# A change to a kernel

A Trainium2 kernel in Tile. Each change is traced through the code before it is run; then its result is given, and at the end why.

## The inputs

From the reference program:

~~~python
D_MODEL = 1024
BATCH = 1
SEQ = 512
DEPTH = 1
CHUNK = 64
D_MIX = D_MODEL
HEAD_DIM = 64
ATT_WIDTH = 3 * D_MIX // 8
ATT_HEADS = ATT_WIDTH // HEAD_DIM
ATT_PAST_CHUNKS = 8
ATT_BAND = (ATT_PAST_CHUNKS + 1) * CHUNK
REL_CLIP = 128
ML_WIDTH = 3 * D_MIX // 8
ML_HEADS = ML_WIDTH // HEAD_DIM
CONV_WIDTH = 4
GLA_WIDTH = D_MIX - ATT_WIDTH - ML_WIDTH
GLA_HEADS = 4
GLA_DV = GLA_WIDTH // GLA_HEADS
GLA_DK = GLA_DV // 2
GLA_KW = GLA_HEADS * GLA_DK
GLA_RANK = 16
GLA_TAU = 16.0
IN_SPLITS = (ATT_WIDTH, ATT_WIDTH, ATT_WIDTH, ATT_WIDTH,
             ML_WIDTH, ML_WIDTH, ML_WIDTH, ML_WIDTH, ML_HEADS, ML_HEADS, ML_WIDTH,
             GLA_KW, GLA_KW, GLA_WIDTH, GLA_RANK, GLA_WIDTH)
D_IN = sum(IN_SPLITS)
EPS = 1e-6
NEG = -1e30
MLA_HEADS = 8
QK_NOPE_DIM = 64
QK_ROPE_DIM = 32
QK_HEAD_DIM = QK_NOPE_DIM + QK_ROPE_DIM
V_HEAD_DIM = 64
Q_LORA_RANK = 256
KV_LORA_RANK = 128
ROPE_THETA = 10000.0
Q_BLOCK = 128
MLA_OUT = MLA_HEADS * V_HEAD_DIM
RWKV_HEADS = 8
def setup_inputs(seed=0):
    out = dict(first_inputs(seed))
    for name, value in second_inputs(seed + 1).items():
        if name != "x":
            out[name + "_2"] = value
    return out
def setup_inputs(seed=0):
    import zlib
    import numpy as np
    out = dict(_drawn_inputs(seed))
    spreads = {}
    factors = {'b_alpha': 2.772,
     'rel_bias': 7.004,
     'q_norm_g_2': 3.966,
     'kv_norm_g_2': 3.301,
     'mla_out_g_2': 4.472,
     'rwkv_w2_2': 8.0,
     'rwkv_a0_2': 4.002,
     'rwkv_a2_2': 4.034,
     'rwkv_k_k_2': 8.0,
     'rwkv_k_a_2': 5.991,
     'rwkv_gn_g_2': 6.605,
     'rwkv_gn_b_2': 7.302,
     'router_b_2': 3.964,
     'exp_b1_2': 8.0,
     'exp_b2_2': 6.427,
     'ln2_g_2': 2.809,
     'ln2_b_2': 2.863}
    for name, (base, spread) in spreads.items():
        noise = np.random.default_rng([zlib.crc32(name.encode()), seed]).standard_normal(out[name].shape)
        drawn = base * np.exp(spread * noise) if base else spread * noise
        out[name] = __import__('jax').numpy.asarray(drawn.astype(out[name].dtype))
    for name, factor in factors.items():
        out[name] = (out[name] * factor).astype(out[name].dtype)
    return out
~~~

## The kernel

This version passes the check below. Parts that the changes do not touch are left out, as marked.

~~~python
import numpy as np
from contextlib import ExitStack
from types import SimpleNamespace
import concourse.bass as bass
from concourse import mybir
F32 = mybir.dt.float32
F32R = mybir.dt.float32r
I32 = mybir.dt.int32
U32 = mybir.dt.uint32
U8 = mybir.dt.uint8
AF = mybir.ActivationFunctionType
OP = mybir.AluOpType
AX = mybir.AxisListType
PSUM = bass.MemoryType.PSUM
P = 128
S = 512
NT = S // P
NI = 2 * NT
D = 1024
KD = D // P
EPS = 1e-6
LN_EPS = 1e-5
GN_EPS = 64e-5
NEG = -1e30
E = 32
# ... lines 26 to 34 stand in the diff
PV = {}
_o = 0
for _n, _w in (("norm_g", 8), ("conv", 24), ("b_alpha", 1), ("bi", 1), ("bf", 1),
               ("mu", 14), ("w0", 4), ("a0", 4), ("k_k", 4), ("k_a", 4), ("r_k", 4), ("emb_g", 8), ("emb_b", 8),
               ("q_g", 2), ("kv_g", 1), ("c", 8), ("ab0", 8), ("ab1", 8), ("ab3", 8), ("ab4", 8), ("ln1_g", 8), ("ln1_b", 8)):
# ... lines 40 to 42 left out
RV = {}
_o = 0
for _n, _w in (("ml_g", 384), ("gla_g", 256), ("final_g", 1024), ("emb_g", 1024), ("emb_b", 1024),
               ("mla_g", 512), ("gn_g", 512), ("gn_b", 512), ("ln1_g", 1024), ("ln1_b", 1024), ("ln2_g", 1024),
               ("ln2_b", 1024), ("router_b", 32), ("ada_b", 6144)):
    RV[_n] = slice(_o, _o + _w)
    _o += _w
RV_N = _o
def constants():
# ... lines 52 to 58 left out
    gm.append(((t // LEVELS[-1] == u // LEVELS[-1]) & (t <= u)).astype(np.float32))
# ... lines 60 to 70 left out
    for n, sz in enumerate((16, 32)):
# ... lines 72 to 75 left out
    c["eye16"] = np.broadcast_to(np.eye(16, dtype=np.float32).reshape(1, 256), (P, 256)).copy()
# ... lines 77 to 85 left out
    c["places"] = np.broadcast_to(np.stack([np.array(PLACES), 32 * np.array(BLOCKS), np.where(e == 0, 2.0 ** 20, 0) - e]),
                                  (P, 3, E)).astype(np.float32)
    c["group"] = (i[:, None] // 32).astype(np.float32)
    c["invf"] = np.broadcast_to((10000.0 ** (-np.arange(0, 32, 2, dtype=np.float64) / 32)).astype(np.float32), (P, 16)).copy()
    return c
class K:
    def __init__(self, tc, nc, I, ctx):
        self.tc, self.nc, self.I, self.ctx = tc, nc, I, ctx
        self.uid = 0
    def pool(self, name, bufs=1, space=None, ctx=None, side=None):
        kw = {} if space is None else {"space": space}
        if side is not None:
            kw["side"] = side
        if space is not bass.MemoryType.DRAM:
            kw["reuse_waits"] = "tile"
        return (ctx or self.ctx).enter_context(self.tc.tile_pool(name=name, bufs=bufs, **kw))
    def t(self, pool, shape, dt=F32, tag=None, bufs=None):
        self.uid += 1
        kw = {}
        if tag is not None:
            kw["tag"] = tag
        if bufs is not None:
            kw["bufs"] = bufs
        return pool.tile(list(shape), dt, name=f"{tag or 't'}_{self.uid}", **kw)
    def unit(self, src, nk, n, parts=None, after=(), gain=None):
# ... lines 111 to 115 left out
        if gain is not None:
            nc.gpsimd.tensor_mul(r, r, gain)
        if parts is None:
# ... lines 119 to 121 left out
        with ExitStack() as order:
            for ins in after:
                order.enter_context(self.tc.issue_after(ins))
            nc.scalar.copy(hi, r)
            nc.vector.tensor_sub(lo, r, hi)
        return hi, lo
    def mm3(self, out, ah, al, bh, bl, first, last):
# ... lines 129 to 131 left out
        return mm(out, al, bh, start=False, stop=last)
    def rsqrt(self, out, x, n, scale, eps):
        self.nc.vector.tensor_scalar(out=out, in0=x, scalar1=scale, scalar2=eps, op0=OP.mult, op1=OP.add)
        return self.nc.gpsimd.tensor_tensor(out=out, in0=out, in1=self.mhalf[:, :n], op=OP.pow)
    def stream(self, ctx, usize, raw, hi, lo, side="right"):
# ... lines 137 to 142 left out
    nc, I = k.nc, k.I
# ... lines 144 to 157 left out
def transpose_split(k, psp, src, nk, hi, lo, scale=None, src_tag=None):
    nc = k.nc
    for kk in range(nk):
        ps = k.t(psp, [P, S], tag="ps")
        for t in range(NT):
            nc.tensor.transpose(ps[:, t * P:(t + 1) * P], src(t, kk), k.ident)
        evac_split(k, ps, hi[:, kk], lo[:, kk], None if scale is None else scale(kk))
def evac_split(k, ps, hi, lo, sc=None):
    nc = k.nc
    if sc is None:
        nc.scalar.copy(hi, ps)
        nc.vector.tensor_sub(lo, ps, hi)
    else:
        nc.scalar.activation(hi, ps, AF.Identity, scale=sc)
        nc.vector.scalar_tensor_tensor(out=lo, in0=ps, scalar=sc, in1=hi.bitcast(F32), op0=OP.mult, op1=OP.subtract)
def block1(k):
    nc, I, tc = k.nc, k.I, k.tc
    st = ExitStack()
    with st:
# ... lines 177 to 182 left out
        y = k.t(yp, [P, NT, D], tag="y")
        w = I["w_in"].rearrange("(k p) n -> p k n", p=P)
        body = ExitStack()
        with body:
# ... lines 187 to 189 left out
            with k.tc.tile_pool(name="x1", bufs=1) as xp:
                junk = k.t(xp, [P, D], tag="junk")
                x = k.t(xp, [P, NT, D], tag="x")
# ... lines 193 to 196 left out
                for t in range(NT):
                    nc.scalar.activation(junk, x[:, t], AF.Square, accum_out=ss[:, t:t + 1])
                    k.rsqrt(rs[:, t:t + 1], ss[:, t:t + 1], 1, 1.0 / D, EPS)
# ... lines 200 to 204 left out
            mod = Mod(k, k.pool("mod", 2, None, mctx, "right"), psb)
            def proj_T(c0, n, evac):
                run_all(proj_T_pieces(c0, n, evac))
            def proj_T_pieces(c0, n, evac):
# ... lines 209 to 211 left out
                for i, (uh, ul) in enumerate(us):
# ... lines 213 to 229 left out
            def proj_tok_pieces(c0, n, evac):
# ... lines 231 to 235 left out
                for i, (uh, ul) in enumerate(us):
# ... lines 237 to 260 left out
        b2 = Block2(k)
# ... lines 262 to 265 left out
        x = k.t(op, [P, NT, D], tag="xr")
        for t in range(NT):
            nc.scalar.dma_start(x[:, t], I["x"][t * P:(t + 1) * P])
        fg = bcast(k, op, "final_g", "fg")
# ... lines 270 to 286 left out
        def finish(ps, t, nh):
            ns = slice(nh * S, (nh + 1) * S)
            xt = x[:, t, ns]
# ... lines 290 to 292 left out
            nc.vector.tensor_mul(xt, xt, fg[:, ns])
            nc.vector.bn_stats(stats[t][:, nh], xt)
            if nh:
                b2.rows(t, x[:, t], stats[t], ss[:, t], ow)
# ... lines 297 to 300 left out
        for n, i in enumerate(order):
# ... lines 302 to 311 left out
        for t in range(NT):
            for i in order:
                product(pss[t], t, i, ur[i])
                if t > 1 and i == order[0]:
                    b2.inputs(t - 2, x[:, t - 2], ow, psp)
            finish(pss[t], t, 1)
        for t in (2, 3):
            b2.inputs(t, x[:, t], ow, psp)
    return b2
def silu2(k, pool, out, ps, n, tag):
    th = k.t(pool, [P, S], tag=tag)[:, :n]
    k.nc.scalar.activation(th, ps, AF.Tanh, scale=0.5)
    k.nc.vector.scalar_tensor_tensor(out=out, in0=th, scalar=1.0, in1=ps, op0=OP.add, op1=OP.mult)
def log_sigmoid(k, pool, out, x, n, rows, bias):
# ... lines 326 to 329 left out
    nc.scalar.activation(a, x, AF.Abs, bias=bias)
    nc.scalar.activation(a, a, AF.Exp, scale=-1.0)
    nc.scalar.activation(a, a, AF.Ln, bias=k.one[rows])
    nc.vector.tensor_scalar(out=m, in0=x, scalar1=bias, scalar2=0.0, op0=OP.add, op1=OP.min)
    nc.vector.tensor_sub(out, m, a)
def gla(k, proj_T, proj_tok, psp, y, ctx, more):
    nc, I = k.nc, k.I
# ... lines 337 to 345 left out
    with k.tc.tile_pool(name="glam", bufs=1) as mp:
# ... lines 347 to 488 left out
def mlstm(k, proj_T, proj_tok, psp, psb, y, mp, mw, more, step, early):
    nc, I = k.nc, k.I
    gctx = ExitStack()
    tp = k.pool("mlt", 1, None, gctx)
    gate = k.t(mp, [P, NT, 38], tag="gate")
    nc.gpsimd.memset(gate, 0.0)
    A = y[:, :, 384:768]
# ... lines 496 to 530 left out
    uT = k.t(mp, [P, NT, 38], tag="uT")
# ... lines 532 to 589 left out
    norm = head_norm(k, mw, num[:, :, :, 0:64], rden.rearrange("p t h -> p (t h)"), A, A, 6, gg)
# ... lines 591 to 597 left out
def attention_inputs(k, a, proj_T_pieces, proj_tok_pieces, ap):
    nc, I = k.nc, k.I
    qk = a.qk = k.t(ap, [P, 6, S], tag="qk")
    v = a.v = k.t(ap, [P, NT, 384], tag="v")
    bias = a.bias = k.t(ap, [P, 6, S], tag="bias")
# ... lines 603 to 617 left out
def attention(k, a, psp, y, aw, step):
    nc = k.nc
    qk, v, bias = a.qk, a.v, a.bias
# ... lines 621 to 638 left out
        st = SimpleNamespace()
# ... lines 640 to 652 left out
    ps = k.t(psp, [P, S], tag="ps")
# ... lines 654 to 697 left out
def bcast(k, pool, name, tag, n=None, off=0, bufs=None, eng=None):
    sl = RV[name]
    n = n or sl.stop - sl.start
    t = k.t(pool, [P, n], tag=tag, bufs=bufs)
    (eng or k.nc.scalar).dma_start(t, k.I["rv"][0:1, sl.start + off:sl.start + off + n].to_broadcast([P, n]))
    return t
# ... lines 704 to 712 left out
    nc, I = k.nc, k.I
# ... lines 714 to 736 left out
        nc.scalar.activation(k.cosn, n, AF.Sin, scale=-1.0, bias=half)
# ... lines 738 to 741 left out
        ps = k.t(psp, [P, S], tag="ps")
# ... lines 743 to 745 left out
class Mod:
# ... lines 747 to 751 left out
        nc.scalar.activation(self.act, c, AF.Tanh, scale=0.5)
# ... lines 753 to 764 left out
        v, kk = divmod(n, KD)
        self.raw.append(k.t(self.pool, [P, D], tag="mraw"))
# ... lines 767 to 780 left out
    def piece(self, v, kk):
# ... lines 782 to 792 left out
        ps = k.t(self.psp, [P, S], tag="ps")
# ... lines 794 to 799 left out
        if v == 5:
            sc, sh = k.modc[:, 2], k.modc[:, 3]
            nc.vector.scalar_tensor_tensor(out=sc, in0=self.cols[:, 2], scalar=1.0, in1=k.pv[:, PV["ab4"]], op0=OP.add, op1=OP.add)
            nc.vector.tensor_mul(sh, sc, k.pv[:, PV["ln1_b"]])
            nc.vector.tensor_mul(sc, sc, k.pv[:, PV["ln1_g"]])
# ... lines 805 to 808 left out
            rows = k.t(self.pool, [P, D], tag="mraw")[:32, :P]
            nc.vector.tensor_copy(rows, ps[:32, :P])
            nc.sync.dma_start(k.modd.rearrange("v (k p) -> (v k) p", p=P), rows)
MR = {n: i for i, n in enumerate(("gt1", "sh2", "sc2", "gt2", "ln1_g", "ln1_b", "emb_g", "emb_b"))}
def mod_rows(k, pool):
# ... lines 814 to 817 left out
    row = lambda sl: k.I["rv"][0, sl].rearrange("(p c) -> p c", p=P)
# ... lines 819 to 825 left out
    sc, sh, g, t = m[:, MR["sc2"]], m[:, MR["sh2"]], m[:, MR["ln1_g"]], b[:, 0]
    nc.vector.tensor_mul(t, m[:, MR["ln1_b"]], sc)
# ... lines 828 to 831 left out
def mod_row(k, pool, name, tag, lo=0, n=D, bufs=None, eng=None):
    t = k.t(pool, [P, n], tag=tag, bufs=bufs)
    v = MR[name]
    (eng or k.nc.scalar).dma_start(t, k.modr[v:v + 1, lo:lo + n].to_broadcast([P, n]))
    return t
def layer_stats(k, pool, x, eps):
    nc = k.nc
    st = k.t(pool, [P, 2, 6], tag="ln_st")
    for j in range(2):
        nc.vector.bn_stats(st[:, j], x[:, j * S:(j + 1) * S])
    mv = k.t(pool, [P, 2], tag="ln_mv")
# ... lines 843 to 849 left out
class Block2:
# ... lines 851 to 860 left out
    def rows(self, t, x, stats, ss, pool):
        k = self.k
        nc = k.nc
        mv = k.t(pool, [P, 2], tag="mv")
# ... lines 865 to 871 left out
        nc.scalar.activation(x, x, AF.Identity, scale=mv[:, 1:2], bias=e[:, 1:2])
        nc.sync.dma_start(self.xd[t * P:(t + 1) * P], x)
    def inputs(self, t, x, pool, psp):
        k = self.k
        nc = k.nc
        if t == 0:
            sc = self.sc = k.t(pool, [P, KD], tag="sc", bufs=1)
            sh = self.sh = k.t(pool, [P, KD], tag="sh", bufs=1)
            nc.vector.scalar_tensor_tensor(out=sc, in0=k.modc[:, 1], scalar=1.0, in1=k.pv[:, PV["emb_g"]], op0=OP.add, op1=OP.mult)
            nc.vector.scalar_tensor_tensor(out=sh, in0=k.modc[:, 1], scalar=1.0, in1=k.pv[:, PV["emb_b"]], op0=OP.add, op1=OP.mult)
            nc.vector.tensor_add(sh, sh, k.modc[:, 0])
        ts = slice(t * P, (t + 1) * P)
        for i in range(2):
            ks = slice(i * 4, i * 4 + 4)
            ps = k.t(psp, [P, S], tag="ps")
            for j in range(4):
                nc.tensor.transpose(ps[:, j * P:(j + 1) * P], x[:, (i * 4 + j) * P:(i * 4 + j + 1) * P], k.ident)
            p3 = ps.rearrange("p (a n) -> p a n", a=4)
            h = k.t(pool, [P, 4, P], tag="hT")
            if i:
                for j in range(4):
                    kk = i * 4 + j
                    nc.scalar.activation(h[:, j], p3[:, j], AF.Identity, scale=self.sc[:, kk:kk + 1], bias=self.sh[:, kk:kk + 1])
            else:
                b3 = lambda a: a[:, ks].unsqueeze(2).to_broadcast([P, 4, P])
                nc.vector.tensor_mul(h, p3, b3(self.sc))
                nc.vector.tensor_add(h, h, b3(self.sh))
            nc.scalar.copy(self.hh[:, ks, ts], h)
            nc.vector.tensor_sub(self.hl[:, ks, ts], h, self.hh[:, ks, ts])
# ... lines 901 to 945 left out
    def residual(self, ctx):
# ... lines 947 to 949 left out
        for nh in range(2):
            ns = slice(nh * S, (nh + 1) * S)
# ... lines 952 to 997 left out
        nc, I = k.nc, k.I
# ... lines 999 to 1033 left out
        k.nc.scalar.activation(out, ps, AF.Identity, scale=self.c["om"][:, f:f + 1])
        k.nc.vector.scalar_tensor_tensor(out=out[:, 1:], in0=ps[:, :S - 1], scalar=k.pv[:, PV["mu"]][:, f:f + 1],
                                         in1=out[:, 1:], op0=OP.mult, op1=OP.add)
    def lora(self):
# ... lines 1038 to 1047 left out
        sh = c["shift"] = k.t(self.rt, [P, 2], tag="shift", bufs=1)
# ... lines 1049 to 1054 left out
        pw, pg, pk = self.proj_T(416 + 1536, 416 + 1664, 416 + 512)
# ... lines 1056 to 1058 left out
        nc.scalar.activation(self.gd, self.gd, AF.Tanh, scale=0.5)
        nc.vector.tensor_scalar(out=self.gd, in0=self.gd, scalar1=0.5, scalar2=0.5, op0=OP.mult, op1=OP.add)
        return pk
    def feature(self, f, km, rm):
# ... lines 1063 to 1067 left out
        T = lambda tag: k.t(rt, [P, S], tag=tag, bufs=1)
        v3 = lambda a: a.rearrange("p (t n) -> p t n", t=NT)
        sq = T("sq")
        nc.scalar.activation(sq, km, AF.Square, scale=k.pv[:, PV["k_k"]][:, f:f + 1])
# ... lines 1072 to 1076 left out
        pw = ps_of()
        nc.tensor.matmul(pw, c["wa2"][0:64, fs], self.wa[0:64], start=True, stop=True)
        th = T("th")
        nc.scalar.activation(th, pw, AF.Tanh, scale=0.5, bias=c["half"][:, f:f + 1])
# ... lines 1081 to 1083 left out
        nc.scalar.activation(ta, pa, AF.Tanh, scale=0.5, bias=c["half"][:, 4 + f:5 + f])
# ... lines 1085 to 1095 left out
        nc.scalar.activation(pd, cs, AF.Exp, scale=-CC, bias=c["shift"][:, 0:1])
# ... lines 1097 to 1121 left out
        kk = T("kh")
# ... lines 1123 to 1132 left out
        ps = k.t(self.psp, [P, S], tag="ps")
# ... lines 1134 to 1177 left out
    def invert(self, f):
# ... lines 1179 to 1183 left out
        T = lambda t: slice(t * P, (t + 1) * P)
# ... lines 1185 to 1225 left out
        py = ps_of()
# ... lines 1227 to 1230 left out
    def chain(self, f):
# ... lines 1232 to 1238 left out
        T = lambda t: slice(t * P, (t + 1) * P)
# ... lines 1240 to 1245 left out
        for t in range(NT):
            mo = k.t(mp, [P, 2, 3, P], tag="mo")
# ... lines 1248 to 1252 left out
            if t % 2 == 0:
                A, B = self.gates(f, t)
            if t < NT - 1:
# ... lines 1256 to 1259 left out
                nc.scalar.copy(kt, ps[:, :2 * P].rearrange("p (a n) -> p a n", a=2))
            yield
            pr = ps_of()
            group = [(hw(a), mo[:, a, 1], q.vt[:, t, hw(a)]) for a in range(2)]
            if state is not None:
                group.append((slice(0, P), q.ar[:, 0, T(t)], state))
            summed(k, pr, group)
            R = k.t(self.rp, [P, P], tag=f"cb{f}")
            nc.scalar.copy(R, pr[:, :P])
# ... lines 1269 to 1276 left out
            if t < NT - 1:
# ... lines 1278 to 1282 left out
                if state is not None:
# ... lines 1284 to 1287 left out
            group = [(hw(a), mo[:, a, 2], q.vt[:, t, hw(a)]) for a in range(2)]
            if state is not None:
                group.append((slice(0, P), q.ar[:, 1, T(t)], state))
            summed(k, po, group + [(hw(a), mo[:, a, 0], SA[:, hw(a)]) for a in range(2)])
            nc.scalar.copy(o[:, t], po[:, :P])
# ... lines 1293 to 1303 left out
    def gates(self, f, t0):
# ... lines 1305 to 1308 left out
        A = k.t(self.mp, [P, 2, P], tag="gA")
        B = k.t(self.mp, [P, 2, P], tag="gB")
        h3 = lambda a: a.rearrange("p t (h d) -> p (t h) d", h=2)
        row = lambda n: c[n][:, fs].unsqueeze(1).to_broadcast([P, 2, P])
# ... lines 1313 to 1317 left out
        nc.vector.tensor_mul(h3(B), h3(q.vt[:, ts]),
                             q.bon[:, ts].rearrange("p t h -> p (t h)").unsqueeze(2).to_broadcast([P, 4, 64]))
        nc.vector.tensor_add(B, B, row("gn_b"))
        nc.vector.tensor_mul(B, pv, B)
        nc.vector.tensor_mul(A, pv, row("gn_g"))
        return A, B
    def group_norm(self, o, A, B):
# ... lines 1325 to 1331 left out
        H = [slice(h * 64, (h + 1) * 64) for h in range(2)]
        for h, hs in enumerate(H):
            nc.scalar.activation(sq, o[:, hs], AF.Square, bias=mean[:, h:h + 1], accum_out=var[:, h:h + 1])
        k.rsqrt(var, var, 2, 1.0 / 64, GN_EPS)
        for h, hs in enumerate(H):
            nc.vector.scalar_tensor_tensor(out=o[:, hs], in0=o[:, hs], scalar=mean[:, h:h + 1], in1=A[:, hs], op0=OP.add, op1=OP.mult)
        for h, hs in enumerate(H):
            nc.vector.scalar_tensor_tensor(out=o[:, hs], in0=o[:, hs], scalar=var[:, h:h + 1], in1=B[:, hs], op0=OP.mult, op1=OP.add)
    def mla_lat(self, lp):
        k = self.k
        nc, I = k.nc, k.I
# ... lines 1343 to 1345 left out
        for ch in range(2):
# ... lines 1347 to 1349 left out
            for i, (uh, ul) in enumerate(us):
# ... lines 1351 to 1358 left out
            for t2 in range(2):
                nc.scalar.copy(lat[:, 2 * t2:2 * t2 + 2, cs], pss[t2][:, :416].rearrange("p (a n) -> p a n", a=2))
        for t in range(NT):
            for j, (a, b) in enumerate(((0, 256), (256, 384))):
# ... lines 1363 to 1370 left out
    def mla_proj(self, ctx):
        k = self.k
        nc, I = k.nc, k.I
        self.mctx = ctx
        ap = self.ap = k.pool("mla", 1, None, ctx, "right")
        self.actx = ExitStack()
        aw = self.aw = k.pool("mlaw", 2, None, self.actx, "right")
        self.cp = k.pool("mlac", 2, None, self.actx, "right")
# ... lines 1379 to 1381 left out
        self.mg = bcast(k, ap, "mla_g", "mla_g")
# ... lines 1383 to 1389 left out
        for j, (a, b, op) in enumerate(((k.cosn, k.sinn, OP.subtract), (k.sinn, k.cosn, OP.add))):
# ... lines 1391 to 1394 left out
        ps = k.t(self.psp, [P, S], tag="ps")
# ... lines 1396 to 1401 left out
        for t in range(NT):
# ... lines 1403 to 1405 left out
            nc.scalar.copy(v[:, t], ps)
    def mla_heads(self, g):
        k = self.k
        nc, I = k.nc, k.I
# ... lines 1410 to 1413 left out
        ps = k.t(self.psp, [P, S], tag="ps")
        k.mm3(ps, uh[:, 0], ul[:, 0], qh[:, 2], ql[:, 2], True, True)
        for a in range(2):
            nc.scalar.copy(kT[0:64, a], ps[a * 64:(a + 1) * 64])
            nc.vector.tensor_copy(kT[64:128, a], k.cst[0:64])
        uh, ul = k.unit(I["w_uq"].rearrange("(k p) n -> p k n", p=P)[:, :, g * 256:(g + 1) * 256], 2, 256)
        for h in range(2):
# ... lines 1421 to 1424 left out
            nc.scalar.copy(qT[0:64, h], ps[0:64])
            nc.vector.tensor_mul(qT[64:128, h], ps[64:128], k.cst[64:128])
        return qT, kT
    def mla_attend(self):
# ... lines 1429 to 1433 left out
        def head(g, i, h, st):
# ... lines 1435 to 1451 left out
            nc.vector.tensor_mul(h3(o, 2), h3(st.po, 2), sums.unsqueeze(2).to_broadcast([P, 2, 64]))
# ... lines 1453 to 1458 left out
            k.rsqrt(rs, rs, 1, 1.0 / S, EPS)
# ... lines 1460 to 1462 left out
        yield from staggered([head(g, i, h, sts[g]) for g in range(4) for i in range(NT) for h in range(2)])
        yield from self.mla_out()
    def mla_out(self):
# ... lines 1466 to 1469 left out
        last = k.t(ap, [P, NT, S], F32R, tag="v")
        mix = [(hi[:, g], lo[:, g]) for g in range(3)] + [(last[:, 0], last[:, 1])]
# ... lines 1472 to 1475 left out
        wp = self.wp = k.pool("mlao", 1, None, self.mctx, "right")
        buf = k.t(ap, [P, NT, S], tag="mixm")
        for nh in range(2):
            ns = slice(nh * S, (nh + 1) * S)
            nc.sync.dma_start(buf[:, nh], k.modr[MR["gt1"]:MR["gt1"] + 1, ns].to_broadcast([P, S]))
        wo = k.I["w_o"].rearrange("(k p) n -> p k n", p=P)
        def units(k0, nh, parts):
            return [k.unit(wo[:, k0 + kk:k0 + kk + 1, nh * S:(nh + 1) * S], 1, S, pp and [a.unsqueeze(1) for a in pp],
                           gain=buf[:, nh:nh + 1] if k0 else None)
                    for kk, pp in enumerate(parts)]
# ... lines 1486 to 1488 left out
        for nh in range(2):
            ns = slice(nh * S, (nh + 1) * S)
            us = units(0, nh, own())
            for t in range(NT):
                ts = slice(t * P, (t + 1) * P)
                x = buf[:, 2 + t % 2]
                nc.sync.dma_start(x, self.base[ts, ns])
                ps = k.t(self.psp, [P, S], tag="ps")
                for kk, (uh, ul) in enumerate(us):
# ... lines 1498 to 1503 left out
                nc.sync.dma_start(self.base[ts, ns], x)
# ... lines 1505 to 1509 left out
        self.us.append(units(4, 1, [(last[:, 2], last[:, 3]), (hi[:, 0], hi[:, 1]), (hi[:, 2], lo[:, 0]), (lo[:, 1], lo[:, 2])]))
    def product(self, t, nh, ps):
        mh, ml = self.mixT[t]
        for kk, (uh, ul) in enumerate(self.us[nh]):
            last = self.k.mm3(ps, mh[:, kk], ml[:, kk], uh[:, 0], ul[:, 0], kk == 0, kk == 3)
        return last.ins
class Tail:
    def __init__(self, k):
        self.k = k
    def setup(self, ctx):
        k = self.k
        nc = k.nc
        mp = self.mp = k.pool("moe", 1, None, ctx, "right")
# ... lines 1523 to 1528 left out
        self.hd = k.t(dp, [S, D], tag="hd")
# ... lines 1530 to 1536 left out
    def ring(self, ctx):
        k = self.k
        k.usize = 2 * D
        if not hasattr(self, "rings"):
            self.rings = [k.pool("rawx", 1, None, ctx, "left")] * EARLY
        else:
            self.rings += [k.pool("rawy", 1, None, ctx, "left")] * (RING - EARLY)
# ... lines 1544 to 1547 left out
        self.k.nc.sync.dma_start(w if len(part.shape) == 2 else w.rearrange("p (h n) -> p h n", h=2), part)
        return w
    def mix_out(self, b):
        k = self.k
        nc, tc = k.nc, k.tc
# ... lines 1553 to 1564 stand in the diff
            self.first = k.t(b.po, [P, P], tag="po")
            def finish(t, nh, ps, r):
                ns = slice(nh * S, (nh + 1) * S)
                x = x3[t][:, ns]
                if nh == 0:
                    r.stats = k.t(pw, [P, 2, 6], tag="bn")
                    r.xT = k.t(pw, [P, KD, P], tag="xT")
                nc.vector.tensor_add(x, x, ps)
                pt = k.t(b.pa, [P, S], tag="pa")
                for j in range(4):
                    nc.tensor.transpose(pt[:, j * P:(j + 1) * P], x[:, j * P:(j + 1) * P], k.ident)
# ... lines 1576 to 1587 stand in the diff
            done = []
            for i in range(n + 4):
                if i < n:
                    ps = k.t(b.pb, [P, S], tag="pb")
                    done.append((ps, b.product(*divmod(i, 2), ps)))
                with tc.issue_after(done[-1][1]):
                    if 1 <= i <= n:
                        t, nh = divmod(i - 1, 2)
                        finish(t, nh, done[i - 1][0], rs[t])
                        if nh:
                            routes.append(self.route(t, rs[t], pw))
                    if i >= n:
                        routes.reverse()
                    routes = [g for g in routes if next(g, routes) is not routes]
            self.after = self.slots(pw, [0], self.first)
    def router(self, psp):
        k = self.k
        nc, I, p = k.nc, k.I, self.mp
        self.rw = k.t(p, [P, KD, E], tag="rws")
        ps = k.t(psp, [P, S], tag="ps")
        with ExitStack() as st:
            rw = k.t(k.pool("rwd", 1, None, st), [P, KD, E], tag="rw")
            nc.scalar.dma_start(rw, I["router_w"].rearrange("(k p) n -> p k n", p=P))
            nc.vector.tensor_mul(self.rw, rw, k.modc[:, 2].unsqueeze(2).to_broadcast([P, KD, E]))
            for kk in range(KD):
                nc.tensor.matmul(ps[:, :E], k.ones, self.rw[:, kk], start=kk == 0, stop=kk == KD - 1)
            for kk in range(KD):
                nc.tensor.matmul(ps[:, E:2 * E], k.modc[:, 3, kk:kk + 1].to_broadcast([P, P]), rw[:, kk], start=kk == 0, stop=kk == KD - 1)
        rb = bcast(k, p, "router_b", "rb")
# ... lines 1617 to 1620 left out
    def biases(self, ctx):
        k = self.k
        self.late = k.pool("late", 1, None, ctx, "right")
        self.b1 = k.t(self.late, [P, 2 * D], tag="b1")
        k.nc.gpsimd.memset(self.b1, 0.0)
        k.nc.scalar.dma_start(self.b1[0:E], k.I["b1"])
    def norm(self, t, r, pool):
        k = self.k
        nc = k.nc
# ... lines 1630 to 1648 stand in the diff
        yield
        pl = k.t(self.psp, [P, S], tag="ps")
        for kk in range(KD):
            nc.tensor.matmul(pl[:, :E], rt.xT[:, kk], self.rw[:, kk], start=kk == 0, stop=kk == KD - 1)
        L = k.t(pool, [P, E], tag="L")
        c = k.t(pool, [P, E], tag="c")
        nc.vector.scalar_tensor_tensor(out=c, in0=self.rsum, scalar=rt.mv[:, 2:3], in1=self.rb, op0=OP.mult, op1=OP.add)
        nc.vector.scalar_tensor_tensor(out=L, in0=pl[:, :E], scalar=rt.mv[:, 1:2], in1=c, op0=OP.mult, op1=OP.add)
# ... lines 1657 to 1674 left out
        nc.scalar.activation(g, v8[:, 0:TOPK], AF.Exp, bias=v8[:, 4:5], accum_out=gs)
        nc.scalar.copy(r.pos[:, t], pp[:, :E])
# ... lines 1677 to 1679 left out
        nc.vector.tensor_mul(tmp, oh, g.unsqueeze(2).to_broadcast([P, TOPK, E]))
# ... lines 1681 to 1684 left out
    def pick(self, pool, ps, e, tiles):
# ... lines 1686 to 1689 left out
        nc.vector.scalar_tensor_tensor(out=pick, in0=r.iota.unsqueeze(1).to_broadcast([P, n, P]), scalar=1.0,
                                       in1=r.pm[:, a:a + n, e:e + 1].to_broadcast([P, n, P]), op0=OP.add, op1=OP.is_equal)
        for i, t in enumerate(tiles):
            nc.tensor.matmul(ps, pick[:, i], r.val[:, t, e], start=t == 0, stop=t == NT - 1)
    def one_hot(self, t, pool):
        r = self.r
        oh = self.k.t(pool, [P, TOPK, E], tag="oh")
        self.k.nc.vector.tensor_tensor(out=oh, in0=r.iota[:, 0:E].unsqueeze(1).to_broadcast([P, TOPK, E]),
                                       in1=r.idf[:, t].unsqueeze(2).to_broadcast([P, TOPK, E]), op=OP.is_equal)
        return oh
    def route_setup(self, pool):
# ... lines 1701 to 1706 left out
        r.before = k.t(pool, [P, NT, E], tag="before")
# ... lines 1708 to 1711 left out
        r.slot = k.t(pool, [P, 2], tag="slot")
# ... lines 1713 to 1728 left out
        self.rows = k.t(pool, [P, E, 4], I32, tag="rows")
        self.gate = k.t(pool, [P, E, 4], tag="gate")
    def slots(self, pool, es, ps=None):
# ... lines 1732 to 1734 left out
        if ps is None:
            ps = k.t(self.psp, [P, S], tag="ps")
            for i, e in enumerate(es):
# ... lines 1738 to 1746 left out
        self.spread_rows(f, n, self.rows[:, es], self.gate[:, es])
        return idx.ins
    def spread_rows(self, f, n, rows, gate):
        k = self.k
        nc = k.nc
        ps = k.t(self.psp, [P, S], tag="ps")
# ... lines 1753 to 1756 left out
        nc.vector.tensor_scalar(out=rows.rearrange("p e b -> p b e"), in0=v[:, :, :, 0], scalar1=4.0, scalar2=self.group,
                                op0=OP.mult, op1=OP.add)
        nc.scalar.copy(gate.rearrange("p e b -> p b e"), v[:, :, :, 1])
    def places_of(self, pool):
# ... lines 1761 to 1787 left out
        for src, dst in ((r.ge, self.gT), (r.pm, mT)):
# ... lines 1789 to 1791 left out
            nc.scalar.copy(dst, pg[W])
        pp = k.t(self.psp, [P, S], tag="ps")
        for i, src in enumerate((self.gT, mT)):
# ... lines 1795 to 1800 left out
    def rest(self, pool):
# ... lines 1802 to 1805 left out
        held = k.t(pool, [E, 1], tag="own")
        nc.vector.tensor_mul(tmp, self.takes[W], self.places[W, 1])
        nc.vector.tensor_reduce(out=held, in_=tmp, axis=AX.X, op=OP.add)
        ps = k.t(self.psp, [P, S], tag="ps")
        nc.tensor.matmul(ps[:, W], held.to_broadcast([E, P]), k.ident[W, W], start=True, stop=True)
        self.held = k.t(pool, [P, E], tag="held")
# ... lines 1812 to 1818 left out
    def make_lists(self, pool):
# ... lines 1820 to 1831 left out
        for t in range(NT):
            tmp = k.t(pool, [P, TOPK, E], tag="tmp")
            nc.vector.tensor_sub(r.pos[:, t], r.pos[:, t], self.held)
            nc.vector.tensor_mul(tmp, self.one_hot(t, pool), r.pos[:, t].unsqueeze(1).to_broadcast([P, TOPK, E]))
# ... lines 1836 to 1841 left out
        for t in range(NT):
            for j in range(TOPK):
# ... lines 1844 to 1846 left out
                for o in scat:
                    tc.declare_no_dep(s.ins, o.ins, reason="each place of the lists is written once")
                scat.append(s)
    def experts(self, ctx):
        k = self.k
        nc, I, tc = k.nc, k.I, k.tc
        self.prev = None
# ... lines 1854 to 1866 stand in the diff
            if j == 0:
                e, takes = 0, k.ident[:, 0:1]
            else:
                e = nc.values_load(self.order[0:1, j:j + 1], engines=[mybir.EngineType.SP], min_val=0, max_val=E - 1)
                takes = self.takes[:, j:j + 1]
            nxt = SimpleNamespace(nb=BLOCKS[j], rows=self.rows[:, j], gate=self.gate[:, j])
            one, nxt.two = self.weight(e)
            then = {}
            if j % 2 == 0 and j + 2 < E:
                then[0] = lambda: self.slots(mw, [j + 2, j + 3])
            if before is not None and before.uT is None:
                then[2] = lambda: self.turn_u(before)
            if j + 1 < E:
                def following():
                    nonlocal x, xg
# ... lines 1882 to 1903 stand in the diff
        self.rest(self.late)
        most = nc.values_load(self.over[0:1, E:E + 1], min_val=0, max_val=S)
        with tc.If(most > 0):
            self.make_lists(mw)
            with tc.For_i(0, E, 1) as e:
# ... lines 1909 to 1914 left out
    def more(self, e, blk):
# ... lines 1916 to 1918 left out
        slots = k.t(self.mw, [P, 2], I32, tag="slots")
        nc.sync.dma_start(slots, self.lists.rearrange("(b p e) two -> b p e two", p=P, e=E)[blk, :, bass.ds(e, 1)]
                          .rearrange("p a two -> p (a two)"))
        takes = k.t(self.mw, [P, 1], tag="pickb")
        nc.vector.tensor_copy(takes, k.ident[:, bass.ds(e, 1)])
        f = k.t(self.mw, [P, 1, 2], tag="f1")
        nc.vector.tensor_copy(f[:, :, 0], slots[:, 0:1])
        nc.vector.tensor_copy(f[:, :, 1], slots[:, 1:2].bitcast(F32))
        rows, gate = (k.t(self.mw, [P, 1, 4], dt, tag=n) for dt, n in ((I32, "rowsb"), (F32, "gateb")))
        self.spread_rows(f, 1, rows, gate)
        x = self.turned(self.gather(slots[:, 0:1]))
        one, two = self.weight(e)
        st = SimpleNamespace(nb=4, rows=rows[:, 0], gate=gate[:, 0], two=two)
# ... lines 1932 to 1934 left out
    def gather(self, slots):
        k = self.k
        xg = k.t(self.mw, [P, D], tag="xg")
        k.nc.gpsimd.indirect_dma_start(out=xg, out_offset=None, in_=self.hd,
                                       in_offset=bass.IndirectOffsetOnAxis(ap=slots, axis=0),
                                       bounds_check=S - 1, oob_is_err=False)
# ... lines 1941 to 1952 stand in the diff
        nc, tc = k.nc, k.tc
        mw = self.mw
        mm = nc.tensor.matmul
        ps = [k.t(self.hp, [P, S], tag="h") for _ in range(st.nb)]
        with ExitStack() as order:
            if self.prev is not None:
                order.enter_context(tc.issue_after(self.prev))
            for i in range(KD):
                if i in then:
                    then[i]()
                w = self.pre.pop(0) if self.pre else self.load(units(i))
                for b in range(st.nb):
                    for c in range(4):
                        last = mm(ps[b][c * 32:(c + 1) * 32], x[:, i, b * 32:(b + 1) * 32], w[:, c * S:(c + 1) * S],
                                  start=i == 0, stop=i == KD - 1)
                if i == KD - 2:
                    pb = k.t(self.psp, [P, S], tag="ps")
                    for c in range(4):
                        mm(pb[c * 32:(c + 1) * 32], takes.to_broadcast([P, 32]), self.b1[:, c * S:(c + 1) * S], start=True, stop=True)
                    bias = k.t(mw, [P, S], tag="bias")
                    nc.scalar.copy(bias, pb)
        self.prev = last.ins
        st.u = [self.swiglu(ps[b], bias) for b in range(st.nb)]
        st.uT = None
    def swiglu(self, ps, bias):
        k = self.k
        nc = k.nc
        mw = self.mw
        h = k.t(mw, [P, S], tag="h")
        nc.vector.tensor_add(h, ps, bias)
        pv = h.rearrange("p (n two) -> p n two", two=2)
        g = k.t(mw, [P, 256], tag="sg")
        l = k.t(mw, [P, 256], tag="sl")
        th = k.t(mw, [P, 256], tag="sth")
        u = k.t(mw, [P, 256], tag="u", bufs=4)
        nc.vector.tensor_scalar_min(g, pv[:, :, 0], LIMIT)
        nc.vector.tensor_scalar(out=l, in0=pv[:, :, 1], scalar1=LIMIT, scalar2=-LIMIT, op0=OP.min, op1=OP.max)
        nc.scalar.activation(th, g, AF.Tanh, scale=0.5 * SWIGLU)
# ... lines 1991 to 1993 left out
    def turn_u(self, st):
        k = self.k
        st.uT = []
        for b0 in range(0, st.nb, 2):
            n = min(2, st.nb - b0)
            ps = k.t(self.psp, [P, S], tag="ps")
            for j in range(2 * n):
# ... lines 2001 to 2007 stand in the diff
        mm = nc.tensor.matmul
        ps = [k.t(self.yp, [P, S], tag="y") for _ in range((st.nb + 1) // 2)]
        of = lambda b: ps[b // 2][:, b % 2 * 256:(b % 2 + 1) * 256]
        with tc.issue_after(self.prev):
            for c in range(4):
                w = (self.pre.pop(0) if self.pre else self.load(st.two(c))).rearrange("p (h n) -> p h n", h=2)
                for h in range(2):
                    for b in range(st.nb):
                        for n in range(4):
                            last = mm(of(b)[n * 32:(n + 1) * 32], st.uT[b][:, h, c * 32:(c + 1) * 32], w[:, h, n * 256:(n + 1) * 256],
                                      start=c + h == 0 and b % 2 == 0,
                                      stop=c == 3 and h == 1 and (b % 2 == 1 or b == st.nb - 1))
        self.prev = last.ins
        yd = self.yd.rearrange("t (n c) -> (t n) c", n=4)
# ... lines 2022 to 2040 stand in the diff
        gt, g, b, b2 = self.lrow
        x = self.x3[t][:, n * S:(n + 1) * S]
        nc.gpsimd.tensor_mul(x, x, g)
        nc.gpsimd.tensor_add(x, x, b)
        ps = k.t(self.psp, [P, S], tag="ps")
        nc.tensor.matmul(ps, self.gT[:, t * P:(t + 1) * P], b2, start=True, stop=True)
        z = k.t(self.mw, [P, S], tag="lbz", bufs=1)
        nc.vector.tensor_mul(z, ps, gt)
# ... lines 2049 to 2065 stand in the diff
            nc.sync.dma_start(ys[t], self.yd[t * P:(t + 1) * P])
# ... lines 2067 to 2083 stand in the diff
                total(t)
            if t:
                norm(t - 1)
def tail(k, t, out):
    with ExitStack() as ctx:
# ... lines 2089 to 2095 left out
def emit(tc, nc, I, out):
    with ExitStack() as ctx:
        k = K(tc, nc, I, ctx)
        setup(k, ctx)
        k.modc = k.t(k.cp, [P, 4, 8], tag="modc")
        dp = k.pool("modd", 1, bass.MemoryType.DRAM)
        k.modd = k.t(dp, [4, D], tag="modd")
        k.modr = k.t(dp, [8, D], tag="modr")
# ... lines 2104 to 2109 left out
def host(inp):
    f = lambda a: np.ascontiguousarray(np.asarray(a))
    col = lambda a: np.asarray(a).reshape(-1, P).T
    pv = np.zeros((P, PV_N), np.float32)
    pv[:, PV["norm_g"]] = col(inp["norm_g"][0])
# ... lines 2115 to 2121 left out
    pv[:, PV["mu"]] = col(mu)
    pv[:, PV["w0"]] = col(g("rwkv_w0_2"))
    pv[:, PV["a0"]] = col(g("rwkv_a0_2"))
    pv[:, PV["k_k"]] = col(g("rwkv_k_k_2"))
    pv[:, PV["k_a"]] = col(g("rwkv_k_a_2"))
    pv[:, PV["r_k"]] = col(g("rwkv_r_k_2"))
    pv[:, PV["emb_g"]] = col(inp["emb_ln_g_2"])
    pv[:, PV["emb_b"]] = col(inp["emb_ln_b_2"])
    pv[:, PV["q_g"]] = col(g("q_norm_g_2"))
    pv[:, PV["kv_g"]] = col(g("kv_norm_g_2"))
    pv[:, PV["c"]] = col(inp["c_2"])
    ab = g("ada_b_2")
    pv[:, PV["ab0"]] = col(ab[0:D])
    for i in (1, 3, 4):
        pv[:, PV["ab%d" % i]] = col(ab[i * D:(i + 1) * D])
    pv[:, PV["ln1_g"]] = col(g("ln1_g_2"))
    pv[:, PV["ln1_b"]] = col(g("ln1_b_2"))
    rv = np.zeros((1, RV_N), np.float32)
    for n, a in (("ml_g", g("ml_norm_g")), ("gla_g", g("gla_norm_g")), ("final_g", inp["final_g"]),
                 ("emb_g", inp["emb_ln_g_2"]), ("emb_b", inp["emb_ln_b_2"]), ("mla_g", g("mla_out_g_2")),
                 ("gn_g", g("rwkv_gn_g_2")), ("gn_b", g("rwkv_gn_b_2")), ("ln1_g", g("ln1_g_2")), ("ln1_b", g("ln1_b_2")),
                 ("ln2_g", g("ln2_g_2")), ("ln2_b", g("ln2_b_2")), ("router_b", g("router_b_2")), ("ada_b", ab)):
        rv[0, RV[n]] = np.asarray(a)
# ... lines 2145 to 2150 left out
    out = {"x": f(inp["x"][0]), "w_in": f(inp["w_in"][0]), "w_out": f(inp["w_out"][0]), "w_alpha": f(inp["w_alpha"][0]),
           "relx": f(relx), "pv": pv, "rv": rv,
# ... lines 2153 to 2155 left out
           "router_w": f(g("router_w_2")), "exp_w1": f(g("exp_w1_2")), "exp_w2": f(g("exp_w2_2").reshape(E, 4, 2, P, D).transpose(0, 1, 3, 2, 4)), "b1": f(g("exp_b1_2")),
           "b2": f(g("exp_b2_2"))}
    out.update(constants())
    return out
def kernel(**inputs):
# ... lines 2161 to 2164 left out
    arrays = {"in_" + n: a for n, a in host(inputs).items()}
    I = {n[3:]: nc.dram_tensor(n, a.shape, mybir.dt.from_np(a.dtype), kind="ExternalInput").ap() for n, a in arrays.items()}
    out = nc.dram_tensor("out", (S, D), F32, kind="ExternalOutput").ap()
# ... lines 2168 to 2170 left out
    return r.results[0]["out"].reshape(1, S, D)
~~~

## The check

Each version is built for the chip and then run in the instruction-level simulator with its race detector on. The run must end, and the outputs must be finite and agree with the reference within bounds. A version can fail by a data race, a semaphore race, a deadlock, NaN or inf, wrong values, a read of memory that it has not written, or a refusal by the build. The simulator fills memory that was never written with NaN and refuses most reads of bytes that still belong to an earlier tile. Tile gives a tile its slot at its first write; tiles of one tag take their slots in the order in which the code first writes them, while other ready work may be reordered; a deadlock over slots is found when the kernel is built. The race detector takes semaphore waits and drains, with what follows from them, as order. Queue order serves between TensorE's matmuls and transposes, except in the row-tile case below; on another engine it does not order a compute instruction's write after an earlier compute instruction's read, whatever the distance. It also counts as data races, when nothing orders them, two engines on one PSUM bank and 32-partition quadrant, reads included; two matmuls from different row tiles of one tiling mode into one bank and quadrant; and two Pool instructions in which different Q7 cores both read or both write the same 16 partitions, the cores being counted from each operand's start partition. A wait on an engine's compute instruction covers its earlier compute instructions. Most reads of SBUF or PSUM bytes last written under another tensor's name are refused, padding included.

## Change 1, to the kernel above

~~~diff
--- before.py
+++ after.py
@@ -26,9 +26,10 @@
 TOPK = 4
 LIMIT = 7.0
 RING = 13
-EARLY = 11
+EARLY = 12
 PLACES = [0] + [r for pair in zip(range(17, E), range(2, 17)) for r in pair]
 PLACES[17:17] = [1]
+PLACES[-2:] = PLACES[:-3:-1]
 BLOCKS = [4 if r == 1 else 3 if r < 17 else 2 for r in PLACES]
 LEVELS = (64, 32, 16, 8)
 SWIGLU = 1.702
@@ -1553,12 +1554,10 @@
         x3 = self.x3 = [k.t(b.mixp, [P, D], tag=f"ar{t}") for t in range(NT)]
         self.yd = b.yd
         with ExitStack() as st:
-            p = k.pool("mo", 1, None, st, "right")
             pw = k.pool("mow", 2, None, st)
             self.psp = b.psp
             for t in range(NT):
                 nc.sync.dma_start(x3[t], b.base[t * P:(t + 1) * P])
-            sc, sh = (mod_row(k, p, n, n) for n in ("sc2", "sh2"))
             one, two = self.weight(0)
             self.loads = -1
             self.pre = [self.load(part) for part in ([one(i) for i in range(KD)] + [two(i) for i in range(4)])[:EARLY]]
@@ -1576,12 +1575,7 @@
                 nc.scalar.copy(r.xT[:, nh * 4:nh * 4 + 4], pt.rearrange("p (a n) -> p a n", a=4))
                 nc.vector.bn_stats(r.stats[:, nh], x)
                 if nh:
-                    scaled = self.norm(t, r, pw)
-                    if t:
-                        with tc.issue_after(scaled):
-                            self.inputs(t - 1, nc.gpsimd, p, sc, sh)
-                    if t == NT - 1:
-                        self.inputs(t, nc.vector, p, sc, sh)
+                    self.norm(t, r, pw)
             n = 2 * NT
             rs = [SimpleNamespace() for _ in range(NT)]
             routes = []
@@ -1630,19 +1624,10 @@
         x = self.x3[t]
         mv = r.mv = k.t(pool, [P, 3], tag="mv")
         nc.vector.bn_aggr(mv[:, 0:2], r.stats)
-        scaled = k.rsqrt(mv[:, 1:2], mv[:, 1:2], 1, 1.0, LN_EPS)
+        k.rsqrt(mv[:, 1:2], mv[:, 1:2], 1, 1.0, LN_EPS)
         nc.vector.scalar_tensor_tensor(out=mv[:, 2:3], in0=mv[:, 0:1], scalar=-1.0, in1=mv[:, 1:2], op0=OP.mult, op1=OP.mult)
         nc.scalar.activation(x, x, AF.Identity, scale=mv[:, 1:2], bias=mv[:, 2:3])
-        return scaled.ins
-    def inputs(self, t, eng, pool, sc, sh):
-        k = self.k
-        nc = k.nc
-        x = self.x3[t]
-        h = k.t(pool, [P, D], tag="h", bufs=2)
-        eng.tensor_mul(h, x, sc)
-        eng.tensor_add(h, h, sh)
-        q = nc.scalar if eng is nc.vector else eng
-        q.dma_start(self.hd[t * P:(t + 1) * P], h)
+        nc.scalar.dma_start(self.hd[t * P:(t + 1) * P], x)
     def route(self, t, rt, pool):
         k = self.k
         nc = k.nc
@@ -1854,13 +1839,17 @@
         self.mw = mw = k.pool("moew", 2, None, ctx, "right")
         xg = [k.t(mw, [P, D], tag="xg") for _ in range(2)]
         for x in xg:
-            nc.gpsimd.memset(x, 0.0)
+            nc.vector.memset(x, 0.0)
         xg = self.gather(self.idx[:, 0:1])
         self.pre += [self.load(self.weight(0)[1](i)) for i in range(EARLY - KD, 4)]
         self.biases(ctx)
         x = self.turned(xg)
         self.places_of(self.late)
         self.slots(mw, [1])
+        self.gt2 = k.t(self.late, [P, 256], tag="gt2q")
+        for n in range(4):
+            v = MR["gt2"]
+            nc.scalar.dma_start(self.gt2[n * 32:(n + 1) * 32], k.modr[v:v + 1, n * 256:(n + 1) * 256].to_broadcast([32, 256]))
         xg = self.gather(self.idx[:, 1:2])
         before = None
         for j in range(E):
@@ -1882,22 +1871,24 @@
                     x = self.turned(xg)
                     if j + 2 < E:
                         xg = self.gather(self.idx[:, j + 2:j + 3])
-                then[4] = following
+                if j:
+                    then[4] = following
             self.up(nxt, x, takes, one, then)
             if before is not None:
                 self.down(before)
             if j == 0:
                 self.turn_u(nxt)
                 self.down(nxt)
+                following()
                 nxt = None
             before = nxt
-            with tc.issue_after(self.behind):
+            with tc.issue_after(self.sc):
                 if j in (2, 10):
                     self.last_rows(j // 8)
                 if j == E - 1:
                     self.final_rows()
             if j in LB:
-                with tc.issue_after(self.behind):
+                with tc.issue_after(self.sc):
                     self.last_bias(*divmod(LB.index(j), NT))
         self.turn_u(before)
         self.down(before)
@@ -1941,12 +1932,19 @@
         return xg
     def turned(self, xg):
         k = self.k
+        col = lambda a, kk: k.modc[:, a, kk:kk + 1]
         x = k.t(self.mw, [P, KD, P], tag="x")
         for i in range(2):
             ps = k.t(self.psp, [P, S], tag="ps")
             for j in range(4):
                 k.nc.tensor.transpose(ps[:, j * P:(j + 1) * P], xg[:, (i * 4 + j) * P:(i * 4 + j + 1) * P], k.ident)
-            k.nc.scalar.copy(x[:, i * 4:i * 4 + 4], ps.rearrange("p (a n) -> p a n", a=4))
+            for j in range(4):
+                kk = i * 4 + j
+                if j % 2:
+                    k.nc.vector.tensor_scalar(out=x[:, kk], in0=ps[:, j * P:(j + 1) * P], scalar1=col(2, kk), scalar2=col(3, kk),
+                                              op0=OP.mult, op1=OP.add)
+                else:
+                    k.nc.scalar.activation(x[:, kk], ps[:, j * P:(j + 1) * P], AF.Identity, scale=col(2, kk), bias=col(3, kk))
         return x
     def up(self, st, x, takes, units, then):
         k = self.k
@@ -2001,7 +1999,7 @@
                 k.nc.tensor.transpose(ps[:, j * P:(j + 1) * P], st.u[b0 + j // 2][:, j % 2 * P:(j % 2 + 1) * P], k.ident)
             uT = k.t(self.mw, [P, 4, P], tag="uT")
             st.uT += [uT[:, 0:2], uT[:, 2:4]][:n]
-            self.behind = k.nc.scalar.copy(uT[:, :2 * n], ps[:, :2 * n * P].rearrange("p (a n) -> p a n", a=2 * n)).ins
+            k.nc.scalar.copy(uT[:, :2 * n], ps[:, :2 * n * P].rearrange("p (a n) -> p a n", a=2 * n))
     def down(self, st):
         k = self.k
         nc, tc = k.nc, k.tc
@@ -2022,19 +2020,22 @@
         done = []
         for b in range(st.nb):
             y = k.t(self.mw, [P, 256], tag="y", bufs=4)
-            nc.scalar.activation(y, of(b), AF.Copy, scale=st.gate[:, b:b + 1])
+            nc.vector.scalar_tensor_tensor(out=y, in0=of(b), scalar=st.gate[:, b:b + 1], in1=self.gt2, op0=OP.mult, op1=OP.mult)
             s = nc.gpsimd.indirect_dma_start(out=yd, out_offset=bass.IndirectOffsetOnAxis(ap=st.rows[:, b:b + 1], axis=0),
                                              in_=y, in_offset=None, bounds_check=4 * S - 1, oob_is_err=False, compute_op=OP.add)
             for o in done:
                 tc.declare_no_dep(s.ins, o.ins, reason="each slot of an expert is another row")
             done.append(s)
+        self.sc = s.ins
     def last_rows(self, n):
         k = self.k
         ns = slice(n * S, (n + 1) * S)
-        self.lrow = [mod_row(k, self.mw, name, name, n * S, S, 1, k.nc.gpsimd) for name in ("gt2", "ln1_g", "ln1_b")]
-        b2 = k.t(self.mw, [P, S], tag="b2", bufs=1)[0:E]
-        k.nc.gpsimd.dma_start(b2, k.I["b2"][:, ns])
-        self.lrow.append(b2)
+        rows = k.t(self.mw, [P, 4, S], tag="rows", bufs=1)
+        for i, name in enumerate(("gt2", "ln1_g", "ln1_b")):
+            v = MR[name]
+            k.nc.gpsimd.dma_start(rows[:, i], k.modr[v:v + 1, ns].to_broadcast([P, S]))
+        k.nc.gpsimd.dma_start(rows[0:E, 3], k.I["b2"][:, ns])
+        self.lrow = [rows[:, 0], rows[:, 1], rows[:, 2], rows[0:E, 3]]
     def last_bias(self, n, t):
         k = self.k
         nc = k.nc
@@ -2049,17 +2050,14 @@
         nc.gpsimd.tensor_add(x, x, z)
     def final_rows(self):
         k = self.k
-        tags = iter(("gt2", "ln1_g", "ln1_b", "b2", "lbz", "last"))
-        self.frow = {}
-        for name in ("gt2", "ln2_g", "ln2_b"):
-            get = mod_row if name in MR else bcast
-            args = (lambda n: (n * S, S)) if name in MR else (lambda n: (S, n * S))
-            self.frow[name] = [get(k, self.mw, name, next(tags), *args(n), 1, k.nc.gpsimd) for n in range(2)]
+        rows = k.t(self.mw, [P, 2, D], tag="rows", bufs=1)
+        self.frow = [rows[:, 0], rows[:, 1]]
+        for row, name in zip(self.frow, ("ln2_g", "ln2_b")):
+            k.nc.gpsimd.dma_start(row, k.I["rv"][0:1, RV[name]].to_broadcast([P, D]))
     def final(self, out):
         k = self.k
         nc = k.nc
-        gt2, g, b = (self.frow[n] for n in ("gt2", "ln2_g", "ln2_b"))
-        H = [slice(n * S, (n + 1) * S) for n in range(2)]
+        g, b = self.frow
         ys = []
         for t in range(NT):
             ys.append(k.t(self.rings[t], [P, k.usize], tag=f"raw{t}", bufs=1)[:, :D])
@@ -2067,17 +2065,14 @@
         tiny = k.t(self.mw, [P, NT, 4], tag="tiny", bufs=1)
         def total(t):
             x, y, s = self.x3[t], ys[t], tiny[:, t]
-            for n, ns in enumerate(H):
-                nc.vector.tensor_mul(y[:, ns], y[:, ns], gt2[n])
             nc.vector.scalar_tensor_tensor(out=x, in0=x, scalar=1.0, in1=y, op0=OP.mult, op1=OP.add, accum_out=s[:, 0:1])
             nc.vector.tensor_scalar_mul(s[:, 0:1], s[:, 0:1], -1.0 / D)
             nc.scalar.activation(y, x, AF.Square, bias=s[:, 0:1], accum_out=s[:, 1:2])
         def norm(t):
             x, s = self.x3[t], tiny[:, t]
             k.rsqrt(s[:, 1:2], s[:, 1:2], 1, 1.0 / D, LN_EPS)
-            for n, ns in enumerate(H):
-                nc.vector.scalar_tensor_tensor(out=x[:, ns], in0=x[:, ns], scalar=s[:, 0:1], in1=g[n], op0=OP.add, op1=OP.mult)
-                nc.vector.scalar_tensor_tensor(out=x[:, ns], in0=x[:, ns], scalar=s[:, 1:2], in1=b[n], op0=OP.mult, op1=OP.add)
+            nc.vector.scalar_tensor_tensor(out=x, in0=x, scalar=s[:, 0:1], in1=g, op0=OP.add, op1=OP.mult)
+            nc.vector.scalar_tensor_tensor(out=x, in0=x, scalar=s[:, 1:2], in1=b, op0=OP.mult, op1=OP.add)
             nc.sync.dma_start(out[t * P:(t + 1) * P], x)
         for t in range(NT + 1):
             if t < NT:
~~~

### Trace

1. The hunks in order.
- `EARLY` goes from 11 to 12, so there is one more early weight load. The last two `PLACES` swap.
- `mix_out` loses pool "mo", the `sc2`/`sh2` rows and the `inputs` calls.
- `norm` now stores the normalised `x3[t]` straight to `hd`.
- `experts`: the `xg` memsets move to VectorE. A new tile `gt2q` [128, 256] in pool "late" is filled by four DMAs. `following()` for j = 0 moves after `down`. `issue_after` takes `self.sc`.
- `turned` evacuates the PSUM tile per 128 columns, on ScalarE and VectorE alternately, with `modc[:, 2]` and `modc[:, 3]`.
- `turn_u` drops `self.behind`.
- `down` scales on VectorE by gate and `gt2q`, and records `self.sc`.
- `last_rows` and `final_rows` share one tag "rows" with bufs=1.
- `final` drops the gt2 multiply and works on whole rows.

2. `PLACES`. The list is [0], then 15 pairs (17,2) to (31,16), which makes 31 entries. Inserting 1 at index 17 makes 32. The tail was [31, 16]. `PLACES[:-3:-1]` is [16, 31], so the list stays a permutation. `BLOCKS[30:]` becomes [3, 2]. `constants()` and `nxt.nb` both derive from these lists and move together.

3. `EARLY` = 12. The list `one(0..7) + two(0..3)` has 12 entries, and `[:12]` takes all of them. `range(EARLY - KD, 4)` is `range(4, 4)`, which is empty. `up(0)` pops 8 and `down(0)` pops 4, so `pre` empties as before. `rings` becomes 12 × "rawx" plus 1 × "rawy", 13 in all.
Space: one unit is 2048 × 4 B = 8 KiB more during `mix_out`. Pool "mo" released `sc2` 4 KiB, `sh2` 4 KiB and "h" 2 × 4 KiB, which is 16 KiB, so the size drops by 8 KiB. "rawx" is on the left side and "mo" was on the right. The point where "rawx" opens is left out, so that total cannot be formed.

4. Is the value reaching the experts the same? Before, `hd` held `xhat*sc2row + sh2row`, and `mod_rows` folds `ln1_b` in (`tensor_mul(t, m[ln1_b], sc)`). Now `hd` holds `xhat`, and `turned` applies `modc[:, 2]` and `modc[:, 3]`. `Mod.piece` builds `sc = cols + 1 + ab4`, `sh = sc*ln1_b` and `sc *= ln1_g`; the rest of the shift is left out. `router` already uses the same columns as the full scale and shift: `rw * modc[:, 2]` and `modc[:, 3] @ rw`. After the transpose, partition p of block kk is feature kk·128+p, which matches `col(a) = reshape(-1, P).T`. The affine map agrees.

5. What about empty slots? `gather` skips out-of-bounds rows, so they keep the memset zero or older rows. They now become the shift value instead of 0, which is finite. The scatter carries `bounds_check=4*S-1`, and stale nonzero rows already passed through it from the third gather onwards. Those rows add nothing new to `yd`.
The memsets write both "xg" slots under the names of two dummy tiles, as before. VectorE is now the writer and the Pool-issued DMA follows through slot release. This is a cross-engine dependency that Tile tracks.

6. Does `turned` put two engines on one PSUM bank? For i = 0, ScalarE reads columns 0:128 and 256:384, and VectorE reads 128:256 and 384:512. All are in the one bank and cover all four quadrants. The Trainium skill's "PSUM — Partial Sum Buffer" counts a ScalarE read against a VectorE read in one bank × quadrant as a collision, even on disjoint columns. All four reads are of the single tile `ps`, and Tile serialises same-bank pairs of two engines within a tensor. That produces the chain ACT → DVE → ACT → DVE with waits, outside any critical section. The collision is closed by that ordering.
Operands: `tensor_scalar` has one PSUM input and two fp32 pointer scalars of the same dtype. `x` comes from `k.t` with default F32, so no cast is involved.

7. `hd` store against later writes of `x3[t]`. `dma_start(hd, x)` reads `x3[t]` after the in-place activation. The next writer is `last_bias`: `gpsimd.tensor_mul(x, x, g)`. It is the same tile, so a write-after-read wait on the DMA is emitted. The gathers read `hd` after all four stores, through the DRAM tile's dependency.

8. `gt2q` layout. Partitions 32n..32n+31 get `gt2[256n : 256n+256]`. In `down`, `of(b)[n*32:(n+1)*32]` is the product with `w[:, h, n*256:(n+1)*256]`, so quadrant n holds output columns 256n onward. The rows are `4*token + group`, with `group = i // 32`, into `yd` viewed as "(t n) c". The layouts match. The four DMAs cover all 128 partitions and are traced before the first `down`. `late` exists from `biases`.
The `scalar_tensor_tensor` has `in0` in PSUM, and `in1` and the pointer scalar in SBUF, both starting at partition 0. gt2 × Σ equals Σ gt2 ×, and `last_bias` applies `gt` to its own term. This assumes `yd` starts at zero, and the line that initialises it is left out.

9. PSUM reads in `down`. The reader of `yp` tiles changes from ScalarE to VectorE. Blocks 0 and 1 share a bank and are both read by VectorE after the matmuls. Only one reading engine is involved.

10. Slot counts with `following()` moved.
- j = 0: `x0` is consumed by `up(0)`, then `turn_u`, `down`, then `x1 = turned(xg1)` and gather 2. Gather 2 reuses the slot of xg0, which was released by `turned`. It needs `idx[:, 2]`, written by `then[0]` in `up(0)`.
- j = 1: `before` is None, `then[4]` makes `x2` while `x1` is live, which is two "x" slots.
- j = 31: no `following`.
No tag holds more than two live tiles.

11. `self.sc` is set in `down(0)` before its first use. At j = 1 it still names that scatter. The edge applies only to Pool instructions: the row DMAs and the `last_bias` ops. The scatter does not depend on them, because `down` no longer reads anything that `last_rows` writes. No cycle arises there.

12. Tag "rows" with one slot. The tiles are [128, 4, 512] at j = 2 and j = 10, and [128, 2, 1024] at j = 31, each 8 KiB. The j = 10 tile needs the `last_bias(0, ·)` calls finished, and the j = 31 tile needs `last_bias(1, ·)` finished. `LB` is left out. Under the old code the tags "gt2", "ln1_g", "ln1_b" and "b2" had bufs=1 and were reused at the same points, so the same `last_bias` calls already had to finish before those reuses.
Partitions 32:128 of `rows[:, 3]` stay unwritten. Only `rows[0:E, 3]` is read. `self.rows` uses tag "rows" in a different pool. Space in "moew" falls from six 2 KiB tags to 8 + 2 KiB, and `gt2q` adds 1 KiB in "late".

13. `final`. `g` and `b` are [128, 1024], fully written from `rv`. `total` reads `ys[t]` unscaled, which is right after step 8. Consecutive VectorE ops on `x` are tracked read-after-write pairs.

14. Weighing. No printed line leads to a certain failure. The riskiest new access is the alternating ScalarE/VectorE read of one bank in `turned`, closed by all four reads naming the one tile from `ps = k.t(self.psp, [P, S], tag="ps")`. Next come the left-side space for the twelfth ring unit, which cannot be summed, and the single "rows" slot. The forecast is a pass.

Verdict before the run: it passes the check (chance of passing: 73 in 100).

### Result

The version passed the check. It also gave the right result on a Trainium2 chip.

## Why change 1 passed

A near version deadlocked:

~~~text
DeadlockException: Deadlock detected!
Tile xg_3195_17734 (needed by I-17593, BassTileConditionalBlock from kernel.py::1897) is waiting for a slot of tag 'xg' of pool 'moew' (bufs=2); all of that tag's slots are held by xg_3159_17471, xg_3160_17473.
If the tiles on a line above must be live at the same time, raise bufs= for their tag or give some of them another tag.
  line 2158, in kernel: with tile.TileContext(nc) as tc:
~~~

From that version to this one:

~~~diff
--- before.py
+++ after.py
@@ -2031,8 +2031,10 @@
         k = self.k
         ns = slice(n * S, (n + 1) * S)
-        self.lrow = [mod_row(k, self.mw, name, name, n * S, S, 1, k.nc.gpsimd) for name in ("gt2", "ln1_g", "ln1_b")]
-        b2 = k.t(self.mw, [P, S], tag="b2", bufs=1)[0:E]
-        k.nc.gpsimd.dma_start(b2, k.I["b2"][:, ns])
-        self.lrow.append(b2)
+        rows = k.t(self.mw, [P, 4, S], tag="rows", bufs=1)
+        for i, name in enumerate(("gt2", "ln1_g", "ln1_b")):
+            v = MR[name]
+            k.nc.gpsimd.dma_start(rows[:, i], k.modr[v:v + 1, ns].to_broadcast([P, S]))
+        k.nc.gpsimd.dma_start(rows[0:E, 3], k.I["b2"][:, ns])
+        self.lrow = [rows[:, 0], rows[:, 1], rows[:, 2], rows[0:E, 3]]
     def last_bias(self, n, t):
         k = self.k
@@ -2049,5 +2051,8 @@
     def final_rows(self):
         k = self.k
-        self.frow = [bcast(k, self.mw, name, "xg", eng=k.nc.gpsimd) for name in ("ln2_g", "ln2_b")]
+        rows = k.t(self.mw, [P, 2, D], tag="rows", bufs=1)
+        self.frow = [rows[:, 0], rows[:, 1]]
+        for row, name in zip(self.frow, ("ln2_g", "ln2_b")):
+            k.nc.gpsimd.dma_start(row, k.I["rv"][0:1, RV[name]].to_broadcast([P, D]))
     def final(self, out):
         k = self.k
~~~

The easiest place to break was slot lifetime in pool `moew`. The tiles made in `final_rows` at `j == E - 1` are read only in `final`, so they stay live across `with tc.If(most > 0):`. The line that keeps this right is `rows = k.t(self.mw, [P, 2, D], tag="rows", bufs=1)`. No printed allocation inside the block uses tag "rows" of that pool; `more` uses "rowsb". The slot comes free once the `last_bias` calls have read the j = 10 tile, and the passing build shows that they do.

The near version made the two rows with `bcast(k, self.mw, name, "xg", ...)`. That is two tiles on tag "xg", which has `bufs=2`. Inside the block, `more` calls `gather`, which allocates a third "xg" tile. The message says that `xg_3195_17734`, needed by the conditional block, waits while `xg_3159_17471` and `xg_3160_17473` hold all slots. `k.t` numbers its tiles in the order of the calls, and 3159 and 3160 are two "xg" tiles made back to back, 35 calls before the tile that waits. The gathers of the expert loop have the allocations of `turned` between them, and the memset pair lies before the whole loop, so these two are the `ln2_g` and `ln2_b` rows. Their release needs `final`, which follows the block.

The rule comes from the message: tiles live together under one tag cannot outnumber its `bufs`. In the passing version every "xg" tile of the expert loop is consumed by `turned` before the block. The deadlock was found at build, so no program reached a chip.

The trace in hindsight. The forecast held, and step 12 examined the deciding tag, but only for its reuse at j = 10 and j = 31. It never followed the j = 31 tile across `tc.If(most > 0)` or compared "rows" with the tags that `more` allocates, which is where the near version broke. The last sentence of step 10 holds for "x" and "xg" but not for every tag: tag "u" has `bufs=4`, and `st.u` keeps up to four tiles live until `turn_u`. The "no longer" of step 11 is wrong, because the old `down` read nothing from `last_rows` either; the conclusion of that step stands. Step 3 (where "rawx" opens), step 4 (rest of the shift), step 8 (start value of `yd`) and step 12 (`LB`) rested on left-out lines. The passing build settles the space and the single slot. The matching values settle steps 4 and 8 for these inputs. The race detector raised nothing on the shared bank of step 6.

To carry over. When a tile that lives until the end of the kernel is moved to another tag, list every allocation of that tag up to the tile's last read, those inside a later `tc.If` block included. At the least, the tiles live together must not outnumber `bufs`.
